# A change to a kernel

A Trainium2 kernel in raw Bass. Each change is traced through the code before it is run; then its result is given, and at the end why.

## The inputs

From the reference program:

~~~python
D_MODEL = 1024
BATCH = 1
SEQ = 128
DEPTH = 2
DEC_BATCH = 1
DEC_SEQ = 512
PAST_LEN = 128
GRID_W = 64
HEAD_DIM = 64
A_HEADS = 8
A_KV_HEADS = 2
WINDOW = 128
ATTN_BLOCK = 128
B_HEADS = 4
CONV_W = 5
GDN_CHUNK = 64
C_HEADS = 4
HGRN_CHUNK = 64
D_A = A_HEADS * HEAD_DIM
D_KV = A_KV_HEADS * HEAD_DIM
D_B = B_HEADS * HEAD_DIM
D_C = C_HEADS * HEAD_DIM
D_MIX = D_A + D_B + D_C
D_IN = (D_A + 2 * D_KV) + (4 * D_B + 4 * B_HEADS) + 5 * D_C
D_FF = 2816
N_EXPERTS = 8
TOP_K = 2
EXPERT_FF = 1024
ROPE_THETA = 10000.0
NORM_EPS = 1e-5
MASK_VALUE = -1e30
TINY = 1e-30
F32 = jnp.float32
kernel_name = 'hybrid_flow_backbone_step'
~~~

The reference program's inputs, by name, type and shape:

~~~text
x_prompt: float32 [1, 128, 1024]
x_sample: float32 [1, 512, 1024]
cache_k: float32 [1, 2, 128, 2, 64]
cache_v: float32 [1, 2, 128, 2, 64]
state_gdn: float32 [1, 2, 2, 4, 64, 64]
state_hgrn: float32 [1, 2, 2, 4, 64, 64]
c: float32 [1, 1024]
c_ctx: float32 [1024]
w_mod: float32 [2, 1024, 6144]
b_mod: float32 [2, 6144]
w_in: float32 [2, 1024, 3088]
conv_w: float32 [2, 5, 768]
attn_sink: float32 [2, 8]
gdn_a_log: float32 [2, 2, 4]
gdn_dt_bias: float32 [2, 2, 4]
gdn_norm_w: float32 [2, 64]
hgrn_lb: float32 [2, 2, 256]
hgrn_norm_w: float32 [2, 64]
w_out: float32 [2, 1024, 1024]
ln_g: float32 [2, 2, 1024]
ln_b: float32 [2, 2, 1024]
ffn_w1: float32 [1, 1024, 2816]
ffn_w3: float32 [1, 1024, 2816]
ffn_w2: float32 [1, 2816, 1024]
moe_router: float32 [1, 1024, 8]
moe_router_b: float32 [1, 8]
moe_w1: float32 [1, 8, 1024, 1024]
moe_w3: float32 [1, 8, 1024, 1024]
moe_w2: float32 [1, 8, 1024, 1024]
~~~

## The kernel

This version passes the check below. Parts that the changes do not touch are left out, as marked.

~~~python
from contextlib import ExitStack
import numpy as np
import concourse.bass as bass
from concourse import mybir
ALU = mybir.AluOpType
ACT = mybir.ActivationFunctionType
F32 = mybir.dt.float32
F16 = mybir.dt.float16
AX_X = mybir.AxisListType.X
P = 128
D = 1024
KT = D // P
LAT = 512
CTX = 128
NT = LAT + CTX
TT = NT // P
DEPTH = 2
HD = 64
# ... lines 19 to 22 left out
CONV = 5
PADW = NT + 6
CVW = NT + 2
SLAB = 256
LEV = 7
NEAR = [0, 1, 2, 3, 4, 7]
UNITS = 20
SLOTS = 4
# ... lines 31 to 39 left out
          ("mk", 2 * 8 * P), ("rev", 2 * P), ("am", 5 * P), ("tie", 64), ("mean", 1), ("tile", 17), ("cos", LAT), ("sin", LAT),
          ("zero", D), ("near", 2 * 6 * 32)]
CONST_AT = {}
_at = 0
for _n, _w in _WIDTH:
    CONST_AT[_n] = (_at, _w)
    _at += _w
NCONST = _at
# ... lines 48 to 72 left out
    mk = np.zeros((P, 8, P))
# ... lines 74 to 83 left out
    mk = np.stack([mk, mk[::-1, :, ::-1]], 1)[:, :, NEAR].reshape(4, 32, 2, 6, 4, 32)
# ... lines 85 to 87 left out
    before = np.where(b >= a, 0.0, -1e30)
    after = np.where(b <= a, 0.0, -1e30)
# ... lines 90 to 94 left out
def chunk(d, n):
    return 4 if n == 4 else (n if d == 0 else 3 - n)
def cv_col(c):
    return c * P + (2 if c == 4 else 0)
# ... lines 99 to 108 left out
def psum_plan():
# ... lines 110 to 113 left out
    for l in range(DEPTH):
# ... lines 115 to 119 left out
        for x in range(len(units)):
# ... lines 121 to 125 left out
            if x:
                j.append("O" + units[x - 1])
            if l == 0 and x % 2:
# ... lines 129 to 139 stand in the diff
            j += [f"0:E{u + 1}"] if u + 1 < UNITS else []
            j += [f"1:hk{n + 1}"] if x == 1 and n < 4 else []
            j += [f"2:A{u}", f"3:B{u}"]
# ... lines 143 to 155 left out
    plan, turns, base, turn = {}, [0] * SLOTS, {}, 0
    for n, name in enumerate(names):
        for l, at in loops.items():
            if n == at:
                base[l] = list(turns)
        slot = turn % SLOTS
# ... lines 162 to 189 left out
        for l, at in loops.items():
# ... lines 191 to 207 left out
def backbone_kernel(nc, x_prompt, x_sample, cache_k, cache_v, state_gdn, state_hgrn, c, c_ctx, w_mod, b_mod, w_in,
# ... lines 209 to 211 left out
    PS, PS_BASE = psum_plan()
    WP, WP_BASE, WNAMES, SPLIT, SPLIT_BASE = weight_plan()
# ... lines 214 to 220 left out
    with ctx:
# ... lines 222 to 227 left out
        def over(name, shape, at, dt=F32):
            return nc.alloc_sbuf_tensor_at(name, shape, dt, offset=at)
        ADDR = {}
# ... lines 231 to 235 left out
        arena = sb("arena", [P, KT * NT + 5 * NT])
        extra = sb("extra", [P, 2560])
        PADN, CVN = 6 * PADW, 6 * CVW
        mix = sb("mix", [P, PADN + CVN + 6 * NT + TT * 768])
        wbuf = sb("wbuf", [P, 3, 2048])
        va = sb("va", [P, TT, P])
        cachek = sb("cachek", [P, P])
# ... lines 243 to 247 left out
        SG = sb("SG", [P, 4, P])
# ... lines 249 to 264 left out
        ps = ctx.enter_context(nc.psum_tensor("ps", [P, SLOTS, 1024], F32))
# ... lines 266 to 278 left out
        yb = [over("yb0", [P, D], ADDR["modrow"]), over("yb1", [P, D], SPARE)]
        sgate = over("sgate", [P, 2, 256], SPARE + 4096)
        aT = over("aT", [P, 3, 512], ADDR["va"], F16)
# ... lines 282 to 287 stand in the diff
        yg = over("yg", [P, 2, TT, D], ADDR["arena"] + 49152)
        slot_i = over("slot_i", [P, 2, 8], ADDR["gates"] + 512, mybir.dt.int32)
# ... lines 290 to 292 left out
        def mem(t, at, *shape):
            v = t[:, at:at + int(np.prod(shape))]
            if len(shape) == 2:
                return v.rearrange("p (a b) -> p a b", a=shape[0])
            if len(shape) == 3:
                return v.rearrange("p (a b c) -> p a b c", a=shape[0], b=shape[1])
            return v
# ... lines 300 to 306 left out
        ident, blk, rot, am, tie = (cst(n) for n in ("ident", "blk", "rot", "am", "tie"))
# ... lines 308 to 312 left out
        hg, mk, rev = cst("hg", 2, 8), cst("mk", 2, 8), cst("rev", 2)
        inc = hg[:, :, 7]
# ... lines 315 to 325 stand in the diff
        lfd = mem(mix, PADN + CVN + 6 * NT, TT * 512)
        iv = mem(mix, PADN + CVN + 6 * NT + TT * 512, TT, 256)
# ... lines 328 to 330 left out
        lg, top, comb, first, picked, pos, runs = (mem(rts, 40 * i, TT, NE) for i in range(7))
        ggt, geq = (mem(rts, 280 + 320 * i, TT, NE, NE) for i in range(2))
        tq = mem(rts, 920, 3, TT)
        counts, tiles, firsts, ends, slotf, tilef = (mem(rts, 936 + 12 * i, n) for i, n in
# ... lines 335 to 348 left out
        lf2 = mem(arena, 0, TT * 512)
        sqb = mem(arena, 0, 4, CVW)
# ... lines 351 to 361 stand in the diff
        AH = [mem(arena, 6656, 8, P), mem(mix, 0, 8, P)]
        QB = [mem(arena, 7680, 4, P), mem(mix, 1024, 4, P)]
        KK = [mem(extra, 0, 2, 256), mem(mix, 1536, 2, 256)]
        KTt = [mem(extra, 512, 4, P), mem(mix, 2048, 4, P)]
        KD = [mem(extra, 1024, 2, 256), mem(mix, 2560, 2, 256)]
# ... lines 367 to 373 stand in the diff
        lbrow = mem(extra, 0, 2, 512)
        rows = mem(extra, 1024, 3, P)
        LA, BETA, ZA, SP, BG, EGL, GC, EGC = (gates[:, i] for i in range(8))
        w_full = [sem(f"w_full{i}") for i in range(3)]
        ps_full = [sem(f"ps_full{i}") for i in range(SLOTS)]
        ps_free = [sem(f"ps_free{i}") for i in range(SLOTS)]
        sg = {n: sem(n) for n in (
            "act_chain dve_chain pool_chain "
            "tab_in x_in rope_in cache_in state_in out_done yt_out rows_clear s_clear w_hi w_lo wr_hi wr_ready "
            "w_scaled mod_ready x_ready hi_ready oa_hi oa_lo om_hi om_lo a_hi a_lo "
            "siluc_ready lb_in lb_exp h_ready pad_zero conv_done conv_silu rope_ready sm_in sm_exp prob_ready "
# ... lines 385 to 391 stand in the diff
        st_full = [sem(f"st_full{i}") for i in range(3 * MQ)]
        xg_in = [sem(f"xg_in{i}") for i in range(2)]
# ... lines 394 to 401 left out
        bank = [ps[:, b // 2, (b % 2) * 512:(b % 2) * 512 + 512] for b in range(8)]
# ... lines 403 to 407 left out
        class Lane:
            def __init__(self, eng, chain):
                self.eng, self.chain, self.made, self.took = eng, chain, {}, {}
            def do(self, ins, to=None):
                s = to or self.chain
                self.made[s] = self.made.get(s, 0) + 1
                ins.then_inc(sg[s], 1)
                self.eng.wait_ge(sg[s], self.made[s])
            def need(self, s, n=1):
                self.took[s] = self.took.get(s, 0) + n
                self.eng.wait_ge(sg[s], self.took[s])
            def full(self, job):
                slot, turn = PS[job]
                self.eng.wait_ge(ps_full[slot], turn + 1)
                return ps[:, slot]
            def free(self, ins, job):
                slot, turn = PS[job]
                ins.then_inc(ps_free[slot], 1)
                self.eng.wait_ge(ps_free[slot], turn + 1)
            def done(self, job):
                slot, turn = PS[job]
                self.eng.wait_ge(ps_free[slot], turn + 1)
        def wpiece(slot, n=256):
# ... lines 431 to 439 left out
        def split_parts(what):
            region, n, _ = split_of(what)
            return parts(region[:, 0:KT * n], KT, n)
        def heads_of(state, f):
# ... lines 444 to 453 stand in the diff
            return P - 1 if d == 0 else 0
        xo = [(x_sample, t * P) for t in range(4)] + [(x_prompt, 0)]
# ... lines 456 to 465 left out
        def _(sp):
            sp.dma_start(const[:, :], table[:, 0:NRES]).then_inc(sg["tab_in"], 16)
            for t in range(TT):
                src, r = xo[t]
                sp.dma_start(xin[:, t, :], src[0, r:r + P, :]).then_inc(sg["x_in"], 16)
            last = [None] * 3
            def freed(slot):
# ... lines 473 to 475 left out
                if what == "ffn":
                    sp.wait_ge(sg["w_lo"], SPLIT_BASE[l] + 3 * (SLABS[l] - 1) + slot + 1)
                elif what.startswith("mod"):
                    bank, turn = PS[f"{l}.mp{what[3:]}"]
                    sp.wait_ge(ps_full[bank], turn + 1)
                else:
                    sp.wait_ge(sg["w_lo"], SPLIT[f"{l}.{what}"] + 1)
            def fetch(name):
                slot, turn = WP[name]
# ... lines 485 to 487 left out
                dst = wpiece(slot)
# ... lines 489 to 496 left out
                elif what.startswith("wo"):
                    src = w_out[l][:, int(what[2]) * 256:int(what[2]) * 256 + 256]
# ... lines 499 to 508 left out
                for o, i in parts:
                    sp.dma_start(o, i).then_inc(w_full[slot], 64 // len(parts))
            def slab(l, w1, w3, w2, i):
                for slot, src, dst in ((0, w1, wpiece(0)), (1, w3, wpiece(1)),
                                       (2, w2, wbuf[:, 2, :].rearrange("p (t n) -> p t n", t=2))):
                    sp.wait_ge(sg["w_lo"], i * 3 + (SPLIT_BASE[l] + slot - 2))
                    sp.dma_start(dst, src).then_inc(w_full[slot], 64)
            for l in range(DEPTH):
                lo = 0 if l == 0 else WNAMES.index("1.qa0")
                for name in WNAMES[lo:WNAMES.index(f"{l}.wo3") + 1]:
                    if name == "0.wo0":
# ... lines 520 to 525 stand in the diff
                            sp.wait_ge(sg["out_done"], OUTS * l)
                        else:
                            sp.wait_ge(sg["s_clear"], 1)
                        for S, st in ((SG, state_gdn), (SH, state_hgrn)):
                            for f in range(2):
                                sp.dma_start(diag(S, f), heads_of(st[0, l], f)).then_inc(sg["state_in"], 16)
# ... lines 532 to 545 left out
            def stage(e, s, p, fresh=None):
                sp.dma_start(staged(s, p), expert(e, s, p), cond=fresh).then_inc(st_full[3 * (s % MQ) + p], 16)
            slot, turn = PS["1.wo7"]
            sp.wait_ge(ps_full[slot], turn + 1)
# ... lines 550 to 552 left out
            sp.wait_ge(sg["tiles_ready"], 1)
            owner, fresh = {}, {}
            for s in range(MS):
                if s + 4 < MS:
# ... lines 557 to 560 left out
                    for p in range(2):
                        sp.wait_ge(sg["m_lo13"], 2 * s + p + 1)
                        stage(bass.ds(owner[j], 1), s + 4, p, fresh[j])
                if 4 <= s + 1 < MS:
                    sp.wait_ge(sg["m_lo2"], s - 2)
# ... lines 566 to 571 left out
            for t in range(TT):
                sp.dma_start(xr[:, t, :], x1_rows[t * P:(t + 1) * P, :]).then_inc(sg["xr_in"], 16)
            for t in range(TT):
                sp.wait_ge(sg["lnb_ready"], t + 1)
                dst, r = yo[t]
                sp.dma_start(dst[0, r:r + P, :], yg[:, 0, t, :]).then_inc(sg["yt_out"], 16)
            sp.wait_ge(sg["yt_out"], 16 * TT)
            sp.wait_ge(sg["out_done"], OUTS * DEPTH)
        @block.gpsimd
        def _(pool):
# ... lines 582 to 588 left out
            def lower(l, what):
                L.need("w_hi")
                _, n, _ = split_of(what)
                L.do(g.tensor_tensor(split_parts(what)[1], wpiece(WP[f"{l}.{what}"][0], n), split_parts(what)[0],
                                     ALU.subtract), "w_lo")
            for l in range(DEPTH):
# ... lines 595 to 599 left out
                pool.dma_start(mem(arena, 4096, 2 * LAT), table[:, NRES:NRES + 2 * LAT]).then_inc(sg["rope_in"], 16)
                pool.dma_start(cachek[:, :], cache_k[0, l].rearrange("t g d -> t (g d)")).then_inc(sg["cache_in"], 16)
# ... lines 602 to 610 left out
                L.need("conv_silu")
                L.need("lf_ready")
# ... lines 613 to 644 stand in the diff
                    for d in range(2):
                        L.do(g.tensor_tensor(lp[n % 2][1][:, d], lf[:, chunk(d, n), d * 256:(d + 1) * 256],
# ... lines 647 to 674 left out
                for S, dst in ((SG, new_sg), (SH, new_sh)):
                    for f in range(2):
                        pool.dma_start(heads_of(dst[0, l], f), diag(S, f)).then_inc(sg["out_done"], 16)
# ... lines 678 to 709 left out
            def rows_of(j):
                pool.dma_start(xg[:, j % 2, :], xs_rows[j * P:(j + 1) * P, :]).then_inc(xg_in[j % 2], 16)
# ... lines 712 to 738 left out
        def _(act):
            L = Lane(act, "act_chain")
            a = nc.scalar
            def copy(dst, src, job=None, scale=1.0):
                ins = a.activation(dst, src, ACT.Copy, scale=scale)
                L.free(ins, job) if job else L.do(ins)
# ... lines 745 to 793 left out
            for l in range(DEPTH):
# ... lines 795 to 881 left out
                for t in range(TT):
                    s = L.full(J(f"kv{t}"))
                    copy(ktok[:, t, :], s[:, 0:256])
                    copy(vtok[:, t, :], s[:, 256:512], J(f"kv{t}"))
# ... lines 886 to 907 stand in the diff
                    for d in range(2):
                        L.do(a.activation(lp[n % 2][0][:, d], lf[:, chunk(d, n), d * 256:(d + 1) * 256], ACT.Copy),
# ... lines 910 to 1108 left out
        def _(dve):
            L = Lane(dve, "dve_chain")
            v_ = nc.vector
            def tt(o, x, y, op, to=None, job=None):
                ins = v_.tensor_tensor(o, x, y, op)
                L.free(ins, job) if job else L.do(ins, to)
            def ts(o, x, s1, op0, s2=None, op1=ALU.bypass, to=None, job=None):
                ins = v_.tensor_scalar(o, x, s1, s2, op0, op1)
                L.free(ins, job) if job else L.do(ins, to)
            def stt(o, x, s, y, op0, op1, to=None, job=None):
                ins = v_.scalar_tensor_tensor(out=o, in0=x, scalar=s, in1=y, op0=op0, op1=op1)
                L.free(ins, job) if job else L.do(ins, to)
# ... lines 1121 to 1165 left out
            for l in range(DEPTH):
# ... lines 1167 to 1258 left out
                def update(S, slot, weight, job, n, tile):
                    for d in range(2):
                        cc = chunk(d, n) * P
                        tt(hT[:, tile:tile + 2, cc:cc + P], hT[:, tile:tile + 2, cc:cc + P],
                           slot[:, d * 256:d * 256 + 256].rearrange("p (r i) -> p r i", r=2), ALU.add)
                    if n == 3:
                        L.free(v_.memset(S[:, :, :], 0.0), job)
                        return
                    for f in range(2):
                        r0, r1 = f * HD, (f + 1) * HD
                        for x in range(4):
                            stt(S[r0:r1, x, r0:r1], S[r0:r1, x, r0:r1], weight(f, x)[r0:r1],
# ... lines 1271 to 1302 stand in the diff
                def weigh_q(u):
                    n, x = divmod(u, 4)
                    d, r = divmod(x, 2)
                    cc = chunk(d, n) * P
# ... lines 1307 to 1315 left out
                def collect(n):
# ... lines 1317 to 1323 left out
                    tt(A[:, 0:3], A[:, 0:3], A[:, 3:6], ALU.add)
                    tt(A[:, 0], A[:, 0], A[:, 1], ALU.add)
# ... lines 1326 to 1332 stand in the diff
                for u in range(UNITS):
                    n, x = divmod(u, 4)
# ... lines 1335 to 1358 left out
                for t in range(4):
                    L.need("r_ready")
                    at = 2 * P + (t // 2) * 2 + l
# ... lines 1362 to 1472 left out
        def _(pe):
            L = Lane(pe, None)
            mm_, tr_ = nc.tensor.matmul, nc.tensor.transpose
            def open_(job):
                slot, turn = PS[job]
                if turn:
                    pe.wait_ge(ps_free[slot], turn)
                return ps[:, slot]
            def close(ins, job):
                ins.then_inc(ps_full[PS[job][0]], 1)
# ... lines 1483 to 1486 left out
            def mm(o, w, x, first=True, last=True):
                return mm_(o, w, x, start=first, stop=last, skip_group_check=True)
            def wide(s, w, x, first, last):
                mm(s[:, 0:LAT], w, x[:, 0:LAT], first, last)
                return mm(s[:, LAT:NT], w, x[:, LAT:NT], first, last)
# ... lines 1492 to 1535 left out
            for l in range(DEPTH):
# ... lines 1537 to 1629 left out
                for t in range(TT):
                    s = open_(J(f"kv{t}"))
                    cc = cv_col(t)
# ... lines 1633 to 1640 left out
                close(ins, J("gate"))
                if l == 0:
# ... lines 1643 to 1725 stand in the diff
                    if (l, n) == (0, 0):
                        L.need("hg_ready")
# ... lines 1728 to 1960 left out
    for i, shape in enumerate(_OUTS):
# ... lines 1962 to 1965 left out
~~~

## The check

Each version is built for the chip and then run in the instruction-level simulator with its race detector on. The run must end, and the outputs must be finite and agree with the reference within bounds. A version can fail by a data race, a semaphore race, a deadlock, NaN or inf, wrong values, a read of memory that it has not written, or a refusal by the build. The simulator fills memory that was never written with NaN and refuses most reads of bytes that still belong to an earlier tile.

## Change 1, to the kernel above

~~~diff
--- before.py
+++ after.py
@@ -129,11 +129,13 @@
                 j.append("*mt" + str(x // 2))
         j.append("O" + units[-1])
         j += [f"l2{t}" for t in range(4)] + [f"kv{t}" for t in range(TT)] + ["gate"]
-        for n in range(5):
-            j += [f"grow{n}", f"brow{n}", f"G{n}", f"KQ{n}"]
-            for v in range(LEV):
-                j += [f"W{n}_{v}"] + ([f"T{n}__{v}"] if 0 < v < LEV - 1 else []) + ([f"TT{n}_{v}"] if v else [])
-            j += [f"uw{n}", f"vn{n}", f"gs{n}"]
+        j += ["1:grow0", "1:rf0", "2:G0", "2:KQ0"]
+        for n in range(6):
+            a, c, s = n + 1 < 5, n < 5, n > 0
+            j += [f"0:c{n}"] * c + [f"1:grow{n + 1}"] * a + [f"0:w{n}_1"] * c + [f"3:vn{n - 1}"] * s
+            j += [f"0:t{n}_1"] * c + [f"1:rf{n + 1}"] * a + [f"0:w{n}_2"] * c + [f"3:gs{n - 1}"] * s
+            j += [f"0:t{n}_2"] * c + [f"2:G{n + 1}"] * a + [f"0:w{n}_3", f"0:t{n}_3"] * c + [f"2:KQ{n + 1}"] * a
+            j += [f"0:{x}{n}_{v}" for v in (4, 5, 6) for x in "wt"] * c + [f"3:uw{n}"] * c
         j += ["1:hk0", "0:E0"]
         for u in range(UNITS):
             n, x = divmod(u, 4)
@@ -282,6 +284,7 @@
         aval = over("aval", [P, 2, 256], ADDR["va"] + 3072)
         a16 = over("a16", [P, 2, 2, 256], ADDR["lbt"], F16)
         id16 = over("id16", [P, P], ADDR["revb"], F16)
+        nearb = over("nearb", [P, 384], ADDR["cachek"])
         rts = over("rts", [P, 1024], ADDR["SG"])
         rowg = over("rowg", [P, 5, D], ADDR["arena"])
         xr = over("xr", [P, TT, D], ADDR["arena"] + 24576)
@@ -315,11 +318,7 @@
         pad = mem(mix, 0, 6, PADW)
         ktok = mem(mix, 0, TT, 256)
         vtok = mem(mix, TT * 256, TT, 256)
-        kd = mem(mix, 2 * TT * 256, 8, HD)
-        qg = mem(mix, 2 * TT * 256 + 512, 4, P)
         cv = mem(mix, PADN, 6, CVW)
-        u_b = mem(mix, PADN + 4 * CVW, 8, HD)
-        wT_b = mem(mix, PADN + 4 * CVW + 512, 4, P)
         gbc = mem(mix, PADN + CVN, 4, NT)
         qc = mem(mix, PADN + CVN + 4 * NT, 2, NT)
         lf = mem(mix, PADN + CVN + 6 * NT, TT, 512)
@@ -351,11 +350,21 @@
         rsb = [mem(arena, 4 * CVW + CVW * i, CVW) for i in range(2)]
         osq = mem(arena, 0, 4, NT)
         orb = [mem(arena, 4 * NT, NT), mem(extra, 0, NT)]
-        EG, DM, LT, T_, Tt, Wb, AT = [mem(arena, 1024 * i, 8, P) for i in range(7)]
-        vb = mem(arena, 7168, 8, HD)
-        kbg = mem(arena, 7680, 8, HD)
-        CS = [mem(extra, 1024 * i, 8, P) for i in range(2)]
-        vnew = mem(extra, 2048, 8, HD)
+        LT = [mem(arena, 1024 * i, 8, P) for i in range(2)]
+        AT = [mem(arena, 2048 + 1024 * i, 8, P) for i in range(2)]
+        DM, KQ = mem(arena, 4096, 8, P), mem(arena, 5120, 8, P)
+        CS = mem(arena, 6144, 5, 8 * 32)
+        LTc = mem(arena, 7424, 2, 4, 32)
+        Wc, W5 = mem(arena, 7680, 8, 32), mem(arena, 7936, 4, 32)
+        TT2 = mem(extra, 0, 2, 8, 32)
+        T64, W6 = mem(extra, 512, 8, 64), mem(extra, 1024, 4, 64)
+        vnew, kb = mem(extra, 1536, 8, HD), mem(extra, 2048, 4, P)
+        wflat = wbuf[:, :, :].rearrange("p a b -> p (a b)")
+        qg = [mem(wflat, 512 * i, 4, P) for i in range(2)]
+        kd, vb, kbg, u_b = ([mem(wflat, 1024 * j + 512 * i, 8, HD) for i in range(2)] for j in range(1, 5))
+        wT_b = [mem(wflat, 5120 + 512 * i, 4, P) for i in range(2)]
+        EGf = mem(mix, 2 * TT * 256, 4, P)
+        ebg = [mem(mix, 2 * TT * 256 + 512 + 4 * i, 4) for i in range(2)]
         Eb = [mem(arena, 1024 * i, 8, P) for i in range(3)]
         QE = [mem(arena, 3072 + 896 * i, 7, P) for i in range(2)]
         KE = [mem(arena, 4864 + 896 * i, 7, P) for i in range(2)]
@@ -367,7 +376,7 @@
         RV = mem(extra, 1536, 2, 256)
         lp = [parts(mem(extra, 2048, 512), 2, 256), parts(mem(mix, 3072, 512), 2, 256)]
         AC = [mem(mix, 3584 + 1536 * i, 6, 8, 32) for i in range(2)]
-        near = mem(mix, 6656, 2, 6, 32)
+        near = mem(nearb, 0, 2, 6, 32)
         ebl = [mem(mix, 7040 + 4 * i, 4) for i in range(3)]
         hg16 = modrow[:, :].bitcast(F16).rearrange("p (d v i) -> p d v i", d=2, v=8)
         rev16 = revb[:, :].bitcast(F16).rearrange("p (d i) -> p d i", d=2)
@@ -385,7 +394,7 @@
             "f_in f_ln lf_ready l2_sq l2_r l2_ready ab_in ab_exp la_ready g_ready "
             "eg_ready dm_in dm_exp vk_ready cs_ready t_ready "
             "hg_ready lp_hi lp_lo kk_exp kk_ready kd_ready qe_ready ke_ready ah_ready o_zero o_sq r_ready o_ready "
-            "near_in ah_clear z_ready sq_ready rstd_ready xn_ready v_in v_exp "
+            "near_in lt_ready ltc_ready cs0_ready at_ready t64_clear t64_ready tt_ready t5_act t6_act ah_clear z_ready sq_ready rstd_ready xn_ready v_in v_exp "
             "g2_out zero_in id_ready x1_first x1_out picked_ready slots_ready tiles_ready gates_ready xs_out "
             "m_hi13 m_lo13 m_hi2 m_lo2 m_xt m_xhi m_xlo m_up m_silu m_act m_ahi m_alo m_turn m_at "
             "m_down m_yact m_ydve row_in xr_in yg_in mix_ready lnv_ready lnr_ready lnx_ready lng_ready lnb_ready").split()}
@@ -444,10 +453,10 @@
             return state.rearrange("d (r f) k v -> f k (d r) v", f=2)[f]
         def diag(S, f):
             return S[f * HD:(f + 1) * HD, :, f * HD:(f + 1) * HD]
-        def per_half(v, f):
-            return v[:, 4 * f:4 * f + 4].rearrange("p (d r) i -> p d r i", d=2)
         def per_dir(v, d):
-            return v.rearrange("p (f e r) i -> p f e r i", f=2, e=2)[:, :, d]
+            return v[:, 4 * d:4 * d + 4].rearrange("p (f r) i -> p f r i", f=2)
+        def early(d, p):
+            return (64 * p, 64 * p + 32) if d == 0 else (64 * p + 32, 64 * p)
         def gate_of(v, d, c):
             return v[:, d, 4 * c:4 * c + 4].rearrange("p (r f) -> p f r", r=2)
         def last_row(d):
@@ -520,6 +529,9 @@
                         blank = table[:, CONST_AT["zero"][0]:CONST_AT["zero"][0] + D]
                         for j in range(MT):
                             sp.dma_start(xs_rows[j * P:(j + 1) * P, :], blank).then_inc(sg["zero_in"], 16)
+                    if name == f"{l}.wo0":
+                        slot, turn = PS[f"{l}.gs4"]
+                        sp.wait_ge(ps_full[slot], turn + 1)
                     fetch(name)
                     if name == f"{l}.kv":
                         if l:
@@ -613,32 +625,44 @@
                 L.do(g.tensor_tensor(sqb, cv[:, 0:4, :], cv[:, 0:4, :], ALU.mult), "l2_sq")
                 L.need("g_ready")
                 L.done(f"{l}.kv4")
-                for n in range(5):
-                    if n:
-                        L.done(f"{l}.gs{n - 1}")
+                L.do(g.memset(T64, 0.0), "t64_clear")
+                def scaled(n):
+                    if n >= 2:
+                        L.full(f"{l}.uw{n - 2}")
+                        L.full(f"{l}.gs{n - 2}")
                     for d in range(2):
                         cc = chunk(d, n)
                         for dst, src, sc in ((vb, vtok, BETA), (kbg, ktok, BG), (kd, ktok, EGL)):
-                            L.do(g.tensor_tensor(per_dir(dst, d), src[:, cc].rearrange("p (r f j) -> p f r j", r=2, f=2),
+                            L.do(g.tensor_tensor(per_dir(dst[n % 2], d),
+                                                 src[:, cc].rearrange("p (r f j) -> p f r j", r=2, f=2),
                                                  gate_of(sc, d, cc).unsqueeze(3).broadcast_to([P, 2, 2, HD]), ALU.mult))
                     L.need("eg_ready")
-                    for f in range(2):
-                        r0, r1 = f * HD, (f + 1) * HD
-                        for d in range(2):
-                            cc = cv_col(chunk(d, n))
-                            L.do(g.tensor_tensor(qg[r0:r1, 2 * d:2 * d + 2, :], cv[r0:r1, 0:2, cc:cc + P],
-                                                 EG[r0:r1, f * 4 + 2 * d:f * 4 + 2 * d + 2, :], ALU.mult),
-                                 "vk_ready" if f and d else None)
-                    L.done(f"{l}.G{n}")
-                    for v in range(LEV):
-                        if v == 2:
-                            L.need("t_ready")
-                        if v > 2:
-                            L.done(f"{l}.TT{n}_{v - 2}")
-                        for f in range(2):
-                            L.do(g.tensor_tensor(per_half(CS[v % 2], f), per_half(LT, f),
-                                                 mk[:, :, v].unsqueeze(2).broadcast_to([P, 2, 2, P]), ALU.mult),
-                                 "cs_ready" if f else None)
+                    for d in range(2):
+                        cc = cv_col(chunk(d, n))
+                        L.do(g.tensor_copy(ebg[n % 2][:, 2 * d:2 * d + 2], EGf[:, 2 * d:2 * d + 2, last_row(d)]))
+                        L.do(g.tensor_tensor(qg[n % 2][:, 2 * d:2 * d + 2, :], cv[:, 0:2, cc:cc + P],
+                                             EGf[:, 2 * d:2 * d + 2, :], ALU.mult), "vk_ready" if d else None)
+                def attend(n):
+                    L.done(f"{l}.KQ{n}")
+                    if n >= 2:
+                        L.full(f"{l}.gs{n - 2}")
+                    L.do(g.tensor_tensor(AT[n % 2], DM, KQ, ALU.mult), "at_ready")
+                scaled(0)
+                attend(0)
+                for n in range(5):
+                    L.need("ltc_ready")
+                    if n:
+                        L.full(f"{l}.w{n - 1}_4")
+                    for v in range(1, 5):
+                        L.do(g.tensor_tensor(CS[:, v].rearrange("p (d m i) -> p d m i", d=2, m=4), LTc,
+                                             near[:, :, v].unsqueeze(2).broadcast_to([P, 2, 4, 32]), ALU.mult), "cs_ready")
+                    if n < 4:
+                        scaled(n + 1)
+                        attend(n + 1)
+                    L.done(f"{l}.t{n}_4")
+                    for b in range(4):
+                        r = slice(32 * b, 32 * b + 32)
+                        L.do(g.tensor_copy(LT[n % 2][r, :, r], TT2[r, 1]), "tt_ready" if b == 3 else None)
                 L.done(f"{l}.gs4")
                 def lower_gates(n):
                     L.need("lp_hi")
@@ -886,22 +910,68 @@
                 s = L.full(J("gate"))[:, 0:80].rearrange("p (d k n) -> p d k n", d=2, k=2)
                 L.do(a.activation(EGC, s[:, :, 0], ACT.Exp))
                 L.do(a.activation(EGL, s[:, :, 1], ACT.Exp), "v_exp")
-                for n in range(5):
-                    if n:
-                        L.done(J(f"gs{n - 1}"))
-                    s = L.full(J(f"grow{n}"))
-                    L.do(a.activation(EG, s.rearrange("p (m i) -> p m i", m=8), ACT.Exp), "eg_ready")
+                act.dma_start(near.rearrange("p d v i -> p (d v i)"),
+                              table[:, CONST_AT["near"][0]:NCONST]).then_inc(sg["near_in"], 16)
+                def decay(n):
                     L.need("dm_in")
                     L.do(a.activation(DM, DM, ACT.Exp), "dm_exp")
-                    for v in range(1, LEV):
-                        j = J(f"W{n}_{v}")
-                        copy(Wb, L.full(j).rearrange("p (m i) -> p m i", m=8), j)
+                def rows_of(n):
+                    j = J(f"rf{n}")
+                    if n:
+                        act.wait_ge(sg["vk_ready"], 5 * l + n)
+                    L.do(a.activation(EGf, L.full(j)[:, 0:512].rearrange("p (m i) -> p m i", m=4), ACT.Exp), "eg_ready")
+                def products(n):
+                    j = J(f"KQ{n}")
+                    if n:
+                        act.wait_ge(sg["at_ready"], 5 * l + n)
+                    copy(KQ, L.full(j).rearrange("p (m i) -> p m i", m=8), j)
+                def negate(dst, j, m):
+                    s = L.full(j)[:, 0:m * dst.shape[2]].rearrange("p (m i) -> p m i", m=m)
+                    L.free(a.activation(dst, s, ACT.Copy, scale=-1.0), j)
+                rows_of(0)
+                decay(0)
+                products(0)
+                for n in range(5):
+                    L.need("lt_ready")
+                    if n:
+                        act.wait_ge(sg["cs_ready"], 4 * (5 * l + n))
+                    for b in range(4):
+                        r = slice(32 * b, 32 * b + 32)
+                        L.do(a.activation(LTc.rearrange("p d m i -> p (d m) i")[r], LT[n % 2][r, :, r], ACT.Copy),
+                             "ltc_ready" if b == 3 else None)
+                    if n < 4:
+                        decay(n + 1)
+                    negate(Wc, J(f"w{n}_1"), 8)
+                    if n < 4:
+                        rows_of(n + 1)
+                    negate(Wc, J(f"w{n}_2"), 8)
+                    negate(Wc, J(f"w{n}_3"), 8)
+                    if n < 4:
+                        products(n + 1)
+                    negate(Wc, J(f"w{n}_4"), 8)
+                    L.done(J(f"t{n}_4"))
+                    if n == 0:
+                        L.need("t64_clear")
+                    for d in range(2):
+                        for b in range(2):
+                            r = slice(64 * d + 32 * b, 64 * d + 32 * b + 32)
+                            L.do(a.activation(T64[r, 4 * d:4 * d + 4, 32 * b:32 * b + 32], TT2[r, 0, 4 * d:4 * d + 4], ACT.Copy),
+                                 "t64_ready" if (d, b) == (1, 1) else None)
+                    negate(W5, J(f"w{n}_5"), 4)
+                    s = L.full(J(f"t{n}_5")).rearrange("p (m i) -> p m i", i=32)
+                    for p in range(2):
+                        e, z = early(1, p)
+                        L.do(a.activation(LT[n % 2][e:e + 32, 4:8, z:z + 32], s[e:e + 32, 0:4], ACT.Copy))
+                    L.do(a.activation(T64[64:96, 4:8, 32:64], s[64:96, 4:8], ACT.Copy), "t5_act")
+                    negate(W6, J(f"w{n}_6"), 4)
+                    s = L.full(J(f"t{n}_6"))[:, 0:256].rearrange("p (m i) -> p m i", m=4)
+                    L.do(a.activation(LT[n % 2][64:128, 4:8, 0:64], s[64:128], ACT.Copy), "t6_act")
                     s = L.full(J(f"uw{n}"))
-                    copy(u_b, s[:, 0:512].rearrange("p (m i) -> p m i", m=8))
-                    copy(wT_b, s[:, 512:1024].rearrange("p (m i) -> p m i", m=4), J(f"uw{n}"))
+                    if n >= 2:
+                        L.done(J(f"vn{n - 2}"))
+                    copy(u_b[n % 2], s[:, 0:512].rearrange("p (m i) -> p m i", m=8))
+                    copy(wT_b[n % 2], s[:, 512:1024].rearrange("p (m i) -> p m i", m=4), J(f"uw{n}"))
                 L.done(J("gs4"))
-                act.dma_start(near.rearrange("p d v i -> p (d v i)"),
-                              table[:, CONST_AT["near"][0]:NCONST]).then_inc(sg["near_in"], 16)
                 def upper_gates(n):
                     if n >= 2:
                         act.wait_ge(sg["kd_ready"], 5 * l + n - 1)
@@ -1271,32 +1341,85 @@
                                 slot[r0:r1, 512 + x * HD:512 + (x + 1) * HD], ALU.mult, ALU.add,
                                 job=job if (f, x) == (1, 3) else None)
                 L.need("o_zero")
-                for n in range(5):
-                    s = L.full(J(f"grow{n}")).rearrange("p (m i) -> p m i", m=8)
-                    L.need("eg_ready")
+                wide = lambda j: L.full(J(j)).rearrange("p (m i) -> p m i", m=8)
+                both = lambda v: v.rearrange("p (d m) i -> p d m i", d=2)
+                near_of = lambda v: near[:, :, v].unsqueeze(2).broadcast_to([P, 2, 4, 32])
+                def differences(n):
+                    s = wide(f"grow{n}")
+                    if n:
+                        dve.wait_ge(sg["at_ready"], 5 * l + n)
                     for d in range(2):
                         gg = gate_of(GC, d, chunk(d, n)).unsqueeze(3).broadcast_to([P, 2, 2, P])
                         tt(per_dir(DM, d), per_dir(s, d), gg, ALU.subtract, job=J(f"grow{n}") if d else None)
-                    ts(DM, DM, 0.0, ALU.min, to="dm_in")
+                    for d in range(2):
+                        w = am[:, (1 + 2 * d) * P:(2 + 2 * d) * P].unsqueeze(1).broadcast_to([P, 4, P])
+                        stt(DM[:, 4 * d:4 * d + 4], DM[:, 4 * d:4 * d + 4], 0.0, w, ALU.min, ALU.add, to="dm_in" if d else None)
+                def beta_keys(n):
+                    s = L.full(J(f"rf{n}"))[:, 512:1024].rearrange("p (m i) -> p m i", m=4)
+                    dve.wait_ge(sg["eg_ready"], 5 * l + n + 1)
+                    for d in range(2):
+                        cc = cv_col(chunk(d, n))
+                        tt(kb[:, 2 * d:2 * d + 2], cv[:, 2:4, cc:cc + P], s[:, 2 * d:2 * d + 2], ALU.mult,
+                           job=J(f"rf{n}") if d else None)
+                def system(n):
                     L.need("dm_exp")
-                    for f in range(2):
-                        tt(per_half(DM, f), per_half(DM, f), inc.unsqueeze(2).broadcast_to([P, 2, 2, P]), ALU.mult)
-                    eight = lambda j: L.full(J(j)).rearrange("p (m i) -> p m i", m=8)
-                    tt(LT, DM, eight(f"brow{n}"), ALU.mult, job=J(f"brow{n}"))
-                    tt(LT, LT, eight(f"G{n}"), ALU.mult, job=J(f"G{n}"))
-                    tt(AT, DM, eight(f"KQ{n}"), ALU.mult, job=J(f"KQ{n}"))
-                    idb = ident.unsqueeze(1).broadcast_to([P, 8, P])
-                    tt(T_, idb, eight(f"W{n}_0"), ALU.subtract, job=J(f"W{n}_0"))
-                    tt(Tt, idb, CS[0], ALU.subtract, to="t_ready")
-                    for v in range(1, LEV):
-                        if v < LEV - 1:
-                            tt(T_, T_, eight(f"T{n}__{v}"), ALU.subtract, job=J(f"T{n}__{v}"))
-                        tt(Tt, Tt, eight(f"TT{n}_{v}"), ALU.subtract, job=J(f"TT{n}_{v}"))
-                    L.done(J(f"uw{n}"))
-                    s = L.full(J(f"vn{n}"))
-                    tt(vnew, u_b, s[:, 0:512].rearrange("p (m i) -> p m i", m=8), ALU.subtract, job=J(f"vn{n}"))
-                    update(SG, L.full(J(f"gs{n}")), lambda f, x: EG[:, f * 4 + x, last_row(x // 2):last_row(x // 2) + 1],
-                           J(f"gs{n}"), n, 4)
+                    if n >= 2:
+                        L.full(J(f"uw{n - 2}"))
+                    j = f"G{n}"
+                    ins = v_.tensor_tensor(LT[n % 2], DM, wide(j), ALU.mult)
+                    ins.then_inc(sg["lt_ready"], 1)
+                    dve.wait_ge(sg["lt_ready"], 5 * l + n + 1)
+                def add(n, v):
+                    j = J(f"t{n}_{v}")
+                    flat = TT2.rearrange("p a m i -> p (a m i)")
+                    tt(flat, flat, L.full(j)[:, 0:512], ALU.add, job=j)
+                dve.wait_ge(sg["near_in"], 16 * (l + 1))
+                differences(0)
+                beta_keys(0)
+                system(0)
+                for n in range(6):
+                    if n < 5:
+                        L.need("ltc_ready")
+                        tt(CS[:, 0].rearrange("p (d m i) -> p d m i", d=2, m=4), LTc, near_of(0), ALU.mult, to="cs0_ready")
+                    if n < 4:
+                        differences(n + 1)
+                    if n < 5:
+                        j = J(f"c{n}")
+                        if n:
+                            L.full(J(f"t{n - 1}_5"))
+                            dve.wait_ge(sg["tt_ready"], 5 * l + n)
+                            dve.wait_ge(sg["t64_ready"], 5 * l + n)
+                        s = L.full(j)[:, 0:256].rearrange("p (m i) -> p m i", m=8)
+                        tt(both(TT2[:, 0]), near_of(5), both(s), ALU.subtract, job=j)
+                        tt(both(TT2[:, 1]), near_of(5), CS[:, 0].rearrange("p (d m i) -> p d m i", d=2, m=4), ALU.subtract,
+                           to="t_ready")
+                    if n:
+                        j = J(f"vn{n - 1}")
+                        tt(vnew, u_b[(n - 1) % 2], L.full(j)[:, 0:512].rearrange("p (m i) -> p m i", m=8), ALU.subtract, job=j)
+                    if n < 5:
+                        add(n, 1)
+                    if n < 4:
+                        beta_keys(n + 1)
+                    if n < 5:
+                        add(n, 2)
+                    if n:
+                        j = J(f"gs{n - 1}")
+                        update(SG, L.full(j), lambda f, y: ebg[(n - 1) % 2][:, y:y + 1], j, n - 1, 4)
+                    if n < 4:
+                        system(n + 1)
+                    if n == 5:
+                        break
+                    add(n, 3)
+                    add(n, 4)
+                    j = J(f"t{n}_5")
+                    s = L.full(j).rearrange("p (m i) -> p m i", i=32)
+                    for p in range(2):
+                        e, z = early(0, p)
+                        L.do(v_.tensor_copy(LT[n % 2][e:e + 32, 0:4, z:z + 32], s[e:e + 32, 0:4]))
+                    L.free(v_.tensor_copy(T64[32:64, 0:4, 0:32], s[32:64, 4:8]), j)
+                    j = J(f"t{n}_6")
+                    s = L.full(j)[:, 0:256].rearrange("p (m i) -> p m i", m=4)
+                    L.free(v_.tensor_copy(LT[n % 2][0:64, 0:4, 64:128], s[0:64]), j)
                 def keys(n):
                     L.need("kk_exp")
                     ts(KK[n % 2], KK[n % 2], -1.0, ALU.mult, 1.0, ALU.add, to="kk_ready")
@@ -1326,7 +1449,6 @@
                     for b in range(4):
                         r = slice(32 * b, 32 * b + 32)
                         tt(AH[n % 2][r, :, r], A[r, 0], A[r, 2], ALU.add, to="ah_ready" if b == 3 else None)
-                dve.wait_ge(sg["near_in"], 16 * (l + 1))
                 L.need("ah_clear")
                 keys(0)
                 weigh_q(0)
@@ -1643,83 +1765,169 @@
                     pe.wait_ge(sg["state_in"], 64)
                 else:
                     pe.wait_ge(sg["state_in"], 128)
-                problems = [(f, d, r) for f in range(2) for d in range(2) for r in range(2)]
+                problems = [(d, f, r) for d in range(2) for f in range(2) for r in range(2)]
+                paired = [(d, f, r) for r in range(2) for d, f in ((0, 0), (1, 1), (0, 1), (1, 0))]
                 L.done(J("gate"))
-                for n in range(5):
-                    def gate_row(v, d, r, f):
-                        at = 4 * chunk(d, n) + 2 * r + f
-                        return v[:, d, at:at + 1].broadcast_to([P, P])
-                    def at(m):
-                        return slice(m * P, (m + 1) * P)
+                def at(m, w=P):
+                    return slice(m * w, (m + 1) * w)
+                def grow(n):
                     s = open_(J(f"grow{n}"))
-                    for m, (f, d, r) in enumerate(problems):
-                        ins = mm(s[:, at(m)], gate_row(LA, d, r, f), inc[:, d])
+                    for m, (d, f, r) in enumerate(problems):
+                        c = 4 * chunk(d, n) + 2 * r + f
+                        ins = mm(s[:, at(m)], LA[:, d, c:c + 1].broadcast_to([P, P]), inc[:, d])
                     close(ins, J(f"grow{n}"))
-                    s = open_(J(f"brow{n}"))
-                    for m, (f, d, r) in enumerate(problems):
-                        ins = mm(s[:, at(m)], gate_row(BETA, d, r, f), ident)
-                    close(ins, J(f"brow{n}"))
-                    for job, first_tile in ((J(f"G{n}"), 2), (J(f"KQ{n}"), 0)):
-                        s = open_(job)
-                        for m, (f, d, r) in enumerate(problems):
-                            cc = cv_col(chunk(d, n))
-                            r0, r1 = f * HD, (f + 1) * HD
-                            ins = mm(s[:, at(m)], cv[r0:r1, 2 + r, cc:cc + P], cv[r0:r1, first_tile + r, cc:cc + P])
-                        close(ins, job)
-                    L.need("cs_ready")
-                    s = open_(J(f"W{n}_0"))
+                def row_factors(n):
+                    s = open_(J(f"rf{n}"))
+                    for i, (v, w) in enumerate(((LA, None), (BETA, ident))):
+                        for x in range(4):
+                            d, r = divmod(x, 2)
+                            for f in range(2):
+                                c = 4 * chunk(d, n) + 2 * r + f
+                                ins = mm(s[f * HD:(f + 1) * HD, i * 512 + x * P:i * 512 + (x + 1) * P],
+                                         v[:, d, c:c + 1].broadcast_to([P, HD]), inc[:, d] if w is None else w)
+                    close(ins, J(f"rf{n}"))
+                def gram(n, job):
+                    if job == "G":
+                        L.done(J(f"rf{n}"))
+                    s = open_(J(f"{job}{n}"))
+                    for d, f, r in paired:
+                        cc = cv_col(chunk(d, n))
+                        h = slice(f * HD, (f + 1) * HD)
+                        ins = mm(s[:, at(4 * d + 2 * f + r)], cv[h, 2 + r, cc:cc + P],
+                                 kb[h, 2 * d + r] if job == "G" else cv[h, r, cc:cc + P])
+                    close(ins, J(f"{job}{n}"))
+                def tiles(s, at_, lhs, rhs):
                     for m in range(8):
-                        ins = mm(s[:, at(m)], CS[0][:, m], ident)
-                    close(ins, J(f"W{n}_0"))
-                    for v in range(1, LEV):
-                        L.need("cs_ready")
-                        if v == 1:
-                            L.need("t_ready")
-                        else:
-                            L.done(J(f"TT{n}_{v - 1}"))
-                        s = open_(J(f"W{n}_{v}"))
-                        for m in range(8):
-                            ins = mm(s[:, at(m)], CS[v % 2][:, m], T_[:, m])
-                        close(ins, J(f"W{n}_{v}"))
-                        L.done(J(f"W{n}_{v}"))
-                        if v < LEV - 1:
-                            s = open_(J(f"T{n}__{v}"))
-                            for m in range(8):
-                                ins = mm(s[:, at(m)], Tt[:, m], Wb[:, m])
-                            close(ins, J(f"T{n}__{v}"))
-                        s = open_(J(f"TT{n}_{v}"))
-                        for m in range(8):
-                            ins = mm(s[:, at(m)], Wb[:, m], Tt[:, m])
-                        close(ins, J(f"TT{n}_{v}"))
-                    L.need("vk_ready")
-                    L.done(J(f"TT{n}_{LEV - 1}"))
-                    s = open_(J(f"uw{n}"))
-                    for m, (f, d, r) in enumerate(problems):
-                        mm(s[:, m * HD:(m + 1) * HD], Tt[:, m], vb[:, m])
-                        x = 2 * d + r
-                        ins = mm(s[f * HD:(f + 1) * HD, 512 + x * P:512 + (x + 1) * P], kbg[:, m], Tt[:, m])
-                    close(ins, J(f"uw{n}"))
+                        for b in range(4):
+                            r = slice(32 * b, 32 * b + 32)
+                            ins = mm(s[r, at_ + 32 * m:at_ + 32 * m + 32], lhs[r, 32 * m:32 * m + 32], rhs(r, m))
+                    return ins
+                def new_values(n):
+                    if n < 0:
+                        return
                     L.done(J(f"uw{n}"))
-                    s = open_(J(f"vn{n}"))
                     if n:
                         L.done(J(f"gs{n - 1}"))
-                    for x in range(4):
-                        for f in range(2):
-                            m = f * 4 + x
-                            ins = mm(s[:, m * HD:(m + 1) * HD], wT_b[:, x], SG[:, x, f * HD:(f + 1) * HD])
+                    s = open_(J(f"vn{n}"))
+                    for m, (d, f, r) in enumerate(problems):
+                        x = 2 * d + r
+                        ins = mm(s[:, at(m, HD)], wT_b[n % 2][:, x], SG[:, x, f * HD:(f + 1) * HD])
                     close(ins, J(f"vn{n}"))
+                def outputs(n):
+                    if n < 0:
+                        return
                     L.done(J(f"vn{n}"))
-                    L.done(J(f"KQ{n}"))
+                    pe.wait_ge(sg["at_ready"], 5 * l + n + 1)
                     s = open_(J(f"gs{n}"))
                     for x in range(4):
-                        mm(s[:, at(x)], SG[:, x], qg[:, x], True, False)
+                        d, r = divmod(x, 2)
+                        mm(s[:, at(x)], SG[:, x], qg[n % 2][:, x], True, False)
                         for f in range(2):
-                            mm(s[f * HD:(f + 1) * HD, at(x)], vnew[:, f * 4 + x], AT[:, f * 4 + x], False, True)
+                            m = 4 * d + 2 * f + r
+                            mm(s[f * HD:(f + 1) * HD, at(x)], vnew[:, m], AT[n % 2][:, m], False, True)
                     for x in range(4):
+                        d, r = divmod(x, 2)
                         for f in range(2):
-                            ins = mm(s[f * HD:(f + 1) * HD, 512 + x * HD:512 + (x + 1) * HD], kd[:, f * 4 + x],
-                                     vnew[:, f * 4 + x])
+                            m = 4 * d + 2 * f + r
+                            ins = mm(s[f * HD:(f + 1) * HD, 512 + x * HD:512 + (x + 1) * HD], kd[n % 2][:, m], vnew[:, m])
                     close(ins, J(f"gs{n}"))
+                flat = lambda v: v.rearrange("p m i -> p (m i)")
+                def widen(n, v):
+                    j = J(f"w{n}_{v}")
+                    L.need("cs_ready")
+                    if v == 1:
+                        L.need("t_ready")
+                    else:
+                        L.done(J(f"t{n}_{v - 1}"))
+                    close(tiles(open_(j), 0, CS[:, v], lambda r, m: TT2[r, 0, m]), j)
+                def turned(n, v):
+                    j = J(f"t{n}_{v}")
+                    L.done(J(f"w{n}_{v}"))
+                    s = open_(j)
+                    tiles(s, 0, flat(TT2[:, 1]), lambda r, m: Wc[r, m])
+                    close(tiles(s, 256, flat(Wc), lambda r, m: TT2[r, 1, m]), j)
+                grow(0)
+                row_factors(0)
+                gram(0, "G")
+                gram(0, "KQ")
+                for n in range(6):
+                    more = n < 4
+                    if n == 5:
+                        new_values(4)
+                        outputs(4)
+                        break
+                    Tt = LT[n % 2]
+                    L.need("cs0_ready")
+                    close(tiles(open_(J(f"c{n}")), 0, CS[:, 0], lambda r, m: ident[r, r]), J(f"c{n}"))
+                    if more:
+                        grow(n + 1)
+                    widen(n, 1)
+                    new_values(n - 1)
+                    turned(n, 1)
+                    if more:
+                        row_factors(n + 1)
+                    widen(n, 2)
+                    outputs(n - 1)
+                    turned(n, 2)
+                    if more:
+                        gram(n + 1, "G")
+                    widen(n, 3)
+                    turned(n, 3)
+                    if more:
+                        gram(n + 1, "KQ")
+                    widen(n, 4)
+                    turned(n, 4)
+                    j = J(f"w{n}_5")
+                    L.done(J(f"t{n}_4"))
+                    s = open_(j)
+                    for m in range(4):
+                        for p in range(2):
+                            for d in range(2):
+                                e, z = early(d, p)
+                                ins = mm(s[z:z + 32, 32 * m:32 * m + 32], Tt[e:e + 32, 4 * d + m, z:z + 32],
+                                         TT2[e:e + 32, 0, 4 * d + m])
+                    close(ins, j)
+                    L.done(j)
+                    j = J(f"t{n}_5")
+                    s = open_(j)
+                    for m in range(4):
+                        for p in range(2):
+                            for d in range(2):
+                                e, z = early(d, p)
+                                ins = mm(s[e:e + 32, 32 * m:32 * m + 32], W5[z:z + 32, m], TT2[z:z + 32, 1, 4 * d + m])
+                    for m in range(4):
+                        for d in range(2):
+                            e, z = early(d, d)
+                            ins = mm(s[z:z + 32, 128 + 32 * m:160 + 32 * m], TT2[z:z + 32, 1, 4 * d + m], W5[z:z + 32, m])
+                    close(ins, j)
+                    L.done(j)
+                    L.need("t5_act")
+                    L.need("t64_ready")
+                    L.need("tt_ready")
+                    j = J(f"w{n}_6")
+                    s = open_(j)
+                    for m in range(4):
+                        for d in range(2):
+                            e, z = (0, 64) if d == 0 else (64, 0)
+                            ins = mm(s[z:z + 64, 64 * m:64 * m + 64], Tt[e:e + 64, 4 * d + m, z:z + 64], T64[e:e + 64, 4 * d + m])
+                    close(ins, j)
+                    L.done(j)
+                    j = J(f"t{n}_6")
+                    s = open_(j)
+                    for m in range(4):
+                        for d in range(2):
+                            e, z = (0, 64) if d == 0 else (64, 0)
+                            ins = mm(s[e:e + 64, 64 * m:64 * m + 64], W6[z:z + 64, m], Tt[z:z + 64, 4 * d + m, z:z + 64])
+                    close(ins, j)
+                    L.need("vk_ready")
+                    L.done(j)
+                    L.need("t6_act")
+                    s = open_(J(f"uw{n}"))
+                    for m, (d, f, r) in enumerate(problems):
+                        mm(s[:, at(m, HD)], Tt[:, m], vb[n % 2][:, m])
+                        x = 2 * d + r
+                        ins = mm(s[f * HD:(f + 1) * HD, 512 + x * P:512 + (x + 1) * P], kbg[n % 2][:, m], Tt[:, m])
+                    close(ins, J(f"uw{n}"))
                 def keys(n):
                     L.need("kk_ready")
                     L.need("lp_lo")
~~~

### Trace

1. The diff, in order.
   - Plan: the per-chunk jobs are pinned. Slot 0 gets c/w/t, slot 1 gets grow/rf, slot 2 gets G/KQ and slot 3 gets vn/gs/uw.
   - Overlays: `nearb` lies over `cachek`. LT, AT, DM, KQ, CS, LTc, Wc and W5 lie in arena. TT2, T64, W6, vnew and kb lie in extra. qg, kd, vb, kbg, u_b and wT_b lie in wbuf, and EGf and ebg in mix.
   - Semaphores: lt_ready, ltc_ready, cs0_ready, at_ready, t64_clear, t64_ready, tt_ready, t5_act and t6_act are added.
   - Helpers: `per_dir` is reordered to direction-major, and `early` gives block pairs.
   - SP: `wo0` waits on gs4 full.
   - Pool: `scaled`, `attend`, four masked CS tiles and copies of TT2 into LT.
   - ACT: the near load, decay, rows_of, products, negate and the block copies.
   - DVE: differences, beta_keys, system, add, the t5/t6 copies and the moved near wait.
   - PE: a new schedule of 32-row, then 64-row merges.

2. Does the PSUM plan match PE's opening order? The plan begins grow0, rf0 (slot 1), then G0, KQ0 (slot 2). PE runs `grow(0)`, `row_factors(0)`, `gram(0, "G")`, `gram(0, "KQ")`. For n=0 the plan gives c0, grow1, w0_1, t0_1, rf1, w0_2, t0_2, G1, w0_3, t0_3, KQ1, then v=4, 5, 6 and uw0, and PE opens exactly these in turn. At n=2, vn1 sits between w2_1 and t2_1 and gs1 between w2_2 and t2_2 in both. At n=5 only vn4 and gs4 remain. The orders agree.

3. Is wbuf free for the new operands? Its 3 × 2048 = 6144 floats hold qg 0..1023, kd 1024..2047, vb 2048..3071, kbg 3072..4095, u_b 4096..5119 and wT_b 5120..6143, an exact fit. Pool starts after `L.done(f"{l}.kv4")`. `wo0` waits for gs4 full; PE closes gs4 after uw4 and vn4, and DVE has read u_b for vn4 before PE's `L.done(vn4)`. The later wo pieces queue behind wo0 on SP. The weight-order lines are left out; the printed lines show no overlap.

4. Are the double buffers guarded? `scaled(2)` waits on uw0 full and gs0 full, which covers vb, kbg, kd, qg and ebg[0] as matmul operands. ebg[0] is also read by DVE's update(0). `scaled(2)` is called at Pool's n=1 after ltc_ready, and its EGf input needs eg_ready for chunk 2. ACT computes that after w1_1, which PE forms only after DVE's t_ready for chunk 1. DVE's update(0) comes after `add(1, 2)`, so this does not order the ebg copy after update(0). But `rows_of(2)` needs only rf2, and PE opens rf2 before gs0; Pool's `L.full(gs0)` says PE closed it, not that DVE read the old ebg. The writer for chunk 2 writes ebg[0] while update(0), triggered by the same gs0 full, reads it. That is a possible data race, reachable only once chunk 2 begins.

5. Who frees each job at the start? Slot 1: grow0 is read by `differences(0)`, whose d=1 tensor_tensor carries `job=J(f"grow{n}")`, so it is freed. rf0 is read by ACT for columns 0:512 and by DVE for 512:1024. DVE waits on eg_ready first and then frees the job in `beta_keys(0)`, after ACT's read has completed. Both close.

6. Slot 2: which line frees G0? The removed line was `tt(LT, LT, eight(f"G{n}"), ALU.mult, job=J(f"G{n}"))`, where `job` led to `L.free` and `ps_free` += 1. The new `system` does `ins = v_.tensor_tensor(LT[n % 2], DM, wide(j), ALU.mult)`, then `ins.then_inc(sg["lt_ready"], 1)` and a wait on lt_ready. `wide` is only `L.full(J(j))` plus a rearrange. Nothing in it increments ps_free[2]. ACT's only slot 2 job is KQ, through `copy(KQ, ..., j)`. Pool's `L.done(f"{l}.G{n}")` was a wait and is removed. So no printed line of the new block frees a G job.

7. What does KQ0 need? Call G0's turn on slot 2 g. Then KQ0 has turn g+1. `open_` issues `pe.wait_ge(ps_free[slot], turn)`, thus ps_free[2] ≥ g+1, and g+1 is at least 1, so the wait exists. The g earlier jobs supply at most g increments, one each. G0's would be number g+1 and is missing. The next slot 2 releaser is KQ0 itself, which ACT can copy only after PE closes it. PE stops at `gram(0, "KQ")`.

8. Can something else supply the increment? Jobs on slot 2 after KQ0 are opened later on the same in-order PE stream. The base turns used across layers only number turns; they add no increments. No clear is printed in this stretch.

9. Who waits then? ACT has done `rows_of(0)` and `decay(0)`, and stands in `products(0)` on ps_full[2] for KQ0. Pool has done `scaled(0)` and stands in `attend(0)` on `L.done(KQ0)`. DVE finishes `system(0)`, since lt_ready is its own increment, and then stands on ltc_ready. ACT would raise that only after `products(0)`. SP stands at wo0 on gs4 full. PE stands on ps_free[2]. The cycle has no way out.

10. Remaining places, briefly. t5 is read by DVE at quadrants 0, 2, 1 and by ACT at 1, 3, 2 in the same bank with nothing ordering the two. The Trainium skill's PSUM page says reads against reads on one bank and quadrant collide as well. The t6 halves are disjoint, 0:64 against 64:128. DVE's early free of t5 and t6 is covered by PE's waits on t5_act and t6_act before it reuses slot 0. All of this lies beyond KQ0.

11. Weighing: the t5 and ebg overlaps are possible but lie behind the first chunk's KQ0. The missing release of G0 holds on every schedule and comes in layer 0, chunk 0, before any recurrence output. The expected first failure is a hang with PE waiting on ps_free[2].

Verdict before the run: it deadlocks (chance of passing: 3 in 100).

### Result

The version failed with a data race.

~~~text
PsumBankConflict: PSUM bank conflict (core 0): PE WRITE(ps) and the earlier PE WRITE(ps) both use PSUM bank 4, partitions 0-31, and nothing orders them: the earlier instruction is PE instruction #2315 and engine PE is only synchronized with PE instructions through #2314. PSUM collision: two Tensor Engine matmuls from different row tiles (stationary operands at SBUF partitions 0 and 64, tiling mode 64x128) write the same PSUM bank quadrant (partitions 0-127 and 0-127) without ordering. The PE array runs different row tiles of one tiling mode concurrently; on trn2 this is NRT error 1004 (PSUM_COLLISION) at 4 or more fp32 columns per matmul and silently wrong sums at 1-2 columns.
Prior Instruction I-14601 :  PE Matmult wait:S[ps_free2]>=42 out=[dt.float32@ps_set+2048:[[4096, 128], [1, 128]]] in=[dt.float32@extra_53_set+2048:[[2560, 64], [1, 128]], dt.float32@mix_54_set+5160:[[15408, 64], [1, 128]]] start_tensor_calc=True stop_tensor_calc=True tile_size=(64, 128) tile_position=(0, 0) 
Current Instruction I-14603 :  PE Matmult out=[dt.float32@ps_set+2304:[[4096, 128], [1, 128]]] in=[dt.float32@extra_53_set+165888:[[2560, 64], [1, 128]], dt.float32@mix_54_set+991272:[[15408, 64], [1, 128]]] start_tensor_calc=True stop_tensor_calc=True tile_size=(64, 128) tile_position=(64, 0) 
~~~

## Trying a fix

Both writes belong to G0. The earlier one fills `at(0)` from row tile 0, and the current one fills `at(2)` from row tile 64. The changed index `4 * d + 2 * f + r` puts both values of f into bank 4; the old f-major order gave each f its own bank. KQ shares the line. The second half of t5 repeats the slip: quadrants 1 and 2 are written from row tiles 0 and 96, then 32 and 64, in one bank. A repair has to give each row tile a bank and reorder on reading. Moving that half of t5 to column 512 also parts the reads of step 10. Two printed faults stand behind this: `system` never releases G (step 6), so KQ0 would hang, and `scaled` overwrites `ebg` after gs is full, not freed (step 4).

~~~diff
--- before.py
+++ after.py
@@ -454,4 +454,6 @@
         def diag(S, f):
             return S[f * HD:(f + 1) * HD, :, f * HD:(f + 1) * HD]
+        def banked(v, d):
+            return v.rearrange("p (f e r) i -> p f e r i", f=2, e=2)[:, :, d]
         def per_dir(v, d):
             return v[:, 4 * d:4 * d + 4].rearrange("p (f r) i -> p f r i", f=2)
@@ -630,5 +632,5 @@
                     if n >= 2:
                         L.full(f"{l}.uw{n - 2}")
-                        L.full(f"{l}.gs{n - 2}")
+                        L.done(f"{l}.gs{n - 2}")
                     for d in range(2):
                         cc = chunk(d, n)
@@ -925,5 +927,7 @@
                     if n:
                         act.wait_ge(sg["at_ready"], 5 * l + n)
-                    copy(KQ, L.full(j).rearrange("p (m i) -> p m i", m=8), j)
+                    s = L.full(j).rearrange("p (m i) -> p m i", m=8)
+                    for d in range(2):
+                        copy(per_dir(KQ, d), banked(s, d), j if d else None)
                 def negate(dst, j, m):
                     s = L.full(j)[:, 0:m * dst.shape[2]].rearrange("p (m i) -> p m i", m=m)
@@ -933,5 +937,5 @@
                 products(0)
                 for n in range(5):
-                    L.need("lt_ready")
+                    L.done(J(f"G{n}"))
                     if n:
                         act.wait_ge(sg["cs_ready"], 4 * (5 * l + n))
@@ -963,5 +967,5 @@
                         e, z = early(1, p)
                         L.do(a.activation(LT[n % 2][e:e + 32, 4:8, z:z + 32], s[e:e + 32, 0:4], ACT.Copy))
-                    L.do(a.activation(T64[64:96, 4:8, 32:64], s[64:96, 4:8], ACT.Copy), "t5_act")
+                    L.do(a.activation(T64[64:96, 4:8, 32:64], s[64:96, 16:20], ACT.Copy), "t5_act")
                     negate(W6, J(f"w{n}_6"), 4)
                     s = L.full(J(f"t{n}_6"))[:, 0:256].rearrange("p (m i) -> p m i", m=4)
@@ -1366,8 +1370,7 @@
                     if n >= 2:
                         L.full(J(f"uw{n - 2}"))
-                    j = f"G{n}"
-                    ins = v_.tensor_tensor(LT[n % 2], DM, wide(j), ALU.mult)
-                    ins.then_inc(sg["lt_ready"], 1)
-                    dve.wait_ge(sg["lt_ready"], 5 * l + n + 1)
+                    s = wide(f"G{n}")
+                    for d in range(2):
+                        tt(per_dir(LT[n % 2], d), per_dir(DM, d), banked(s, d), ALU.mult, job=J(f"G{n}") if d else None)
                 def add(n, v):
                     j = J(f"t{n}_{v}")
@@ -1417,5 +1420,5 @@
                         e, z = early(0, p)
                         L.do(v_.tensor_copy(LT[n % 2][e:e + 32, 0:4, z:z + 32], s[e:e + 32, 0:4]))
-                    L.free(v_.tensor_copy(T64[32:64, 0:4, 0:32], s[32:64, 4:8]), j)
+                    L.free(v_.tensor_copy(T64[32:64, 0:4, 0:32], s[32:64, 16:20]), j)
                     j = J(f"t{n}_6")
                     s = L.full(j)[:, 0:256].rearrange("p (m i) -> p m i", m=4)
@@ -1794,5 +1797,5 @@
                         cc = cv_col(chunk(d, n))
                         h = slice(f * HD, (f + 1) * HD)
-                        ins = mm(s[:, at(4 * d + 2 * f + r)], cv[h, 2 + r, cc:cc + P],
+                        ins = mm(s[:, at(4 * f + 2 * d + r)], cv[h, 2 + r, cc:cc + P],
                                  kb[h, 2 * d + r] if job == "G" else cv[h, r, cc:cc + P])
                     close(ins, J(f"{job}{n}"))
@@ -1899,5 +1902,5 @@
                         for d in range(2):
                             e, z = early(d, d)
-                            ins = mm(s[z:z + 32, 128 + 32 * m:160 + 32 * m], TT2[z:z + 32, 1, 4 * d + m], W5[z:z + 32, m])
+                            ins = mm(s[z:z + 32, 512 + 32 * m:544 + 32 * m], TT2[z:z + 32, 1, 4 * d + m], W5[z:z + 32, m])
                     close(ins, j)
                     L.done(j)
~~~

Each bank of G and KQ now receives one row tile, and `banked` restores the d-major order for both readers. The second DVE product frees G once, and ACT waits on that count before it copies LT. Slot 0's upper bank is unused by its neighbouring jobs, so t5 fits there. The wait on gs freed closes no cycle: DVE's update needs only CS tiles that Pool has already written. The remaining risk is an overlay or a weight slot fixed by a left-out line. Chance of passing: 66 in 100.

The patched version passed the check.

The run confirms that the hunks together pass; it was not on a chip, and no run tested the hang, `ebg` or t5 hunks alone. They cure the fault. `L.done` also holds Pool's `vb`, `kbg` and `kd` products behind the update, giving up that overlap. `lt_ready` stays listed but unused. The forecast's "needs only CS tiles that Pool has already written" is false: update(n - 2) also follows `outputs(n - 2)`, which waits on `at_ready`. Pool raised that count in `attend(n - 2)`, before it reaches `scaled(n)`, so the wait still closes no cycle. The try's "has to give each row tile a bank" is too strong: a wait between the writes of different row tiles would also order them.

## Why change 1 failed

The rule that decides comes from the message and the Trainium skill's PSUM page: TensorE writes from different row tiles of one tiling mode may not meet in one bank and quadrant unordered. Before the change the f-major `problems` protected G and KQ, since each f filled its own bank.

A chip would be harmed: the page measured error 1004 at four or more fp32 columns, and these matmuls have 128.

The trace in hindsight. Steps 2 and 6 treated gram only as job order and releases. No step laid `paired` against `at(4 * d + 2 * f + r)`; with `h = slice(f * HD, (f + 1) * HD)` and 512 floats per bank, the third matmul shows the clash.

The hang of steps 6 to 9 follows from the printed code, since `system` releases no G job. It was not reached, because the conflict inside G0 comes first. The patched version releases G with `job=J(f"G{n}") if d else None`.

Step 4's ebg race is sound: a full gs says that PE has closed the job, while the release comes at the end of DVE's update. Two details of the step are false: no printed matmul takes `ebg` as an operand, since it is read in DVE's `update`, and `rows_of(2)` needs more than rf2, since it also waits on `vk_ready`. Step 10 saw the t5 reads that DVE and ACT share in quadrants 1 and 2, but missed the two row tiles that write each of those quadrants. Asking who writes a bank, as well as who reads it, finds both hazards.

To carry over. When a change adds matmuls whose operands span fewer than 128 partitions, or reorders their problems or output columns, list for each matmul its row tile, tiling mode, bank and quadrant, and check that no two row tiles of one tiling mode share a bank and quadrant without a wait or an explicit drain between them.
